# A change to a kernel

A Trainium2 kernel in Tile for eight cores. Each change is traced through the code before it is run; then its result is given, and at the end why.

## The inputs

From the reference program:

~~~python
D_MODEL = 1024
BATCH = 1
SEQ = 512
DEPTH = 1
GRID_W = 64
CTX_LEN = 256
EPS = 1e-6
S5_WIDTH = 512
S5_GROUP = 16
S5_GROUPS = S5_WIDTH // S5_GROUP
S5_STATE = 64
S5_DT_MIN = 1e-3
S5_DT_MAX = 1e-1
S5_MAX_RE = -1e-4
DA_HEADS = 4
DA_HEAD_DIM = 64
DA_V_DIM = 2 * DA_HEAD_DIM
DA_QK_WIDTH = DA_HEADS * 2 * DA_HEAD_DIM
DA_WIDTH = DA_HEADS * DA_V_DIM
Q_BLOCK = 128
ROPE_THETA = 10000.0
ROPE_PAIRS = DA_HEAD_DIM // 4
IN_SPLITS = (S5_WIDTH, S5_WIDTH + DA_QK_WIDTH, S5_WIDTH + 2 * DA_QK_WIDTH,
             S5_WIDTH + 2 * DA_QK_WIDTH + DA_WIDTH,
             S5_WIDTH + 2 * DA_QK_WIDTH + DA_WIDTH + D_MODEL)
IN_COLS = S5_WIDTH + 2 * DA_QK_WIDTH + DA_WIDTH + 2 * D_MODEL
N_EXPERTS = 16
EC_CAPACITY = 2
D_EXPERT = 2048
kernel_name = 'hybrid_s5_diffattn_ecmoe_dit_layer'
~~~

The reference program's inputs, by name, type and shape, before any split over the cores:

~~~text
x: bfloat16 [1, 512, 1024]
c: bfloat16 [1, 1024]
ctx: bfloat16 [1, 256, 1024]
c_ctx: bfloat16 [1024]
w_ada: bfloat16 [1, 1024, 6144]
b_ada: bfloat16 [1, 6144]
norm_pre_mix: bfloat16 [1, 1024]
norm_post_mix: bfloat16 [1, 1024]
norm_pre_ffn: bfloat16 [1, 1024]
norm_post_ffn: bfloat16 [1, 1024]
w_in: bfloat16 [1, 1024, 4096]
s5_lam_re: bfloat16 [1, 2, 32, 64]
s5_lam_im: bfloat16 [1, 2, 32, 64]
s5_log_dt: bfloat16 [1, 2, 32]
s5_b_re: bfloat16 [1, 2, 32, 64, 16]
s5_b_im: bfloat16 [1, 2, 32, 64, 16]
s5_c_re: bfloat16 [1, 2, 32, 16, 64]
s5_c_im: bfloat16 [1, 2, 32, 16, 64]
s5_d: bfloat16 [1, 512]
w_glu: bfloat16 [1, 512, 512]
da_lambda: bfloat16 [1, 4, 64]
da_subln: bfloat16 [1, 128]
w_proj_a: bfloat16 [1, 512, 1024]
w_proj_b: bfloat16 [1, 512, 1024]
w_out: bfloat16 [1, 1024, 1024]
w_router: bfloat16 [1, 1024, 16]
w_exp_gate: bfloat16 [1, 16, 1024, 2048]
w_exp_up: bfloat16 [1, 16, 1024, 2048]
w_exp_down: bfloat16 [1, 16, 2048, 1024]
~~~

## The kernel

This version passes the check below. Parts that the changes do not touch are left out, as marked.

~~~python
import numpy as np
import concourse.bass as bass
import concourse.tile as tile
from concourse import mybir
A = mybir.AluOpType
ACT = mybir.ActivationFunctionType
BF = mybir.dt.bfloat16
F16 = mybir.dt.float16
F32 = mybir.dt.float32
I32 = mybir.dt.int32
X = mybir.AxisListType.X
SYNC = lambda: mybir.DependencyInfo(mybir.DependencyClass.Sync, mybir.DependencyReason.DATA)
RG = [list(range(8))]
ALL = ("core_a", "core_b", "hbm")
TWO_PI = 6.2831845
MAGIC = 12582912.0
EPS = 1e-6
T = 8
NC_CTX = 32
NC_LAT = 64
NCH = 96
C_ID, C_PM, C_REV, C_IOTA, C_REP, C_MASK, C_SEL = 0, 128, 256, 352, 448, 576, 580
NCA = 708
C_COS, C_SIN = NCA, NCA + 768
NCONST = NCA + 1536
NFRESH = 2
NX = 15
def input_shard_spec():
    return {
        "w_ada": (None, None, ALL),
        "b_ada": (None, ALL),
        "s5_lam_re": (None, None, ALL, None),
# ... lines 33 to 43 left out
def _consts():
    c = np.zeros((128, NCONST), np.float64)
    c[:, C_ID:C_ID + 128] = np.eye(128)
    p = np.arange(128)
# ... lines 48 to 60 left out
    row, col = tok // 64, tok % 64
# ... lines 62 to 70 left out
    c[:16, C_REP:C_REP + 128] = np.tile(np.eye(16), (1, 8))
    c[:8, C_MASK:C_MASK + 4] = np.tile(np.eye(4), (2, 1))
    c[:8, C_SEL:C_SEL + 128] = np.repeat(np.eye(2), 4, 0).repeat(64, 1)
    return c.astype(np.float16)
def kernel(tc, ins, outs):
    nc = tc.nc
    V, S, G, PE = nc.vector, nc.scalar, nc.gpsimd, nc.tensor
    pid = nc.partition_id()
    half = pid % 2
    head = pid // 2
    cst_d = nc.inline_tensor(_consts(), name="kconst")
    from contextlib import ExitStack
    es = ExitStack()
    with es:
        wp = es.enter_context(tc.sbuf_pool(name="wp", bufs=1))
        keep = es.enter_context(tc.sbuf_pool(name="keep", bufs=1))
        pp = es.enter_context(tc.psum_pool(name="pp", bufs=8))
        mid_cm = tc.sbuf_pool(name="mid", bufs=1)
        mid = mid_cm.__enter__()
        wo = mid.tile([128, 8, 1024], BF, name="wo")
        wpb = mid.tile([128, 4, 1024], BF, name="wpb")
# ... lines 92 to 95 left out
        def bank(shape, dt=F32):
            return pp.tile(shape, dt, name="bank", tag="bank")
        ccs = []
        def open_cc(outs_, n):
            close_cc()
            cm = tc.collective(replica_groups=RG, shared_outs=[o[:] for o in outs_], sems=n)
            cc = cm.__enter__()
            ccs.append((cm, cc, list(cc.sems)))
        def close_cc():
            while ccs:
                ccs.pop()[0].__exit__(None, None, None)
        def gather(out_t, in_t, rearr=None, rep=None, sizes=None):
            _, cc, sems = ccs[-1]
            r = sems.pop(0)
            kw = dict(rearrange=rearr) if rearr else dict(repeat=rep)
            inc = cc.remote_dma_broadcast_einops(out_t[:], in_t[:], remote_sem=r, sizes=sizes, **kw)
            cc.wait_inc(r, inc, acquire=[out_t[:]])
        hM = wp.tile([128, 8, 8, 96], F16, name="hM", tag="hM")
        mod = keep.tile([128, 8, 12], F32, name="mod")
        open_cc([hM, mod], 2)
        ET = mybir.EngineType
        ms = tc.manual_schedule(engines={ET.DVE, ET.Activation, ET.PE, ET.Pool, ET.SP})
        ms.__enter__()
        spid = nc.sync.partition_id()
        PRc = early.tile([16, 128], BF, name="PRc")
        S.dma_start(out=PRc[0:8, :], in_=ins["c"][0].rearrange("(k p) -> k p", p=128))
        S.dma_start(out=PRc[8:16, :], in_=ins["c_ctx"].rearrange("(k p) -> k p", p=128))
        cst = keep.tile([128, NCA], F16, name="cst")
        csb = early.tile([128, NCONST - NCA], F16, name="csb")
        xt = early.tile([96, 1024], BF, name="xt")
        xv = ins["x"][0].rearrange("(c s) d -> c s d", s=8)
        cv = ins["ctx"][0].rearrange("(c s) d -> c s d", s=8)
        nc.sync.dma_start(out=xt[0:32, :], in_=cv[:, bass.ds(spid, 1), :].rearrange("c s d -> c (s d)"))
        nc.sync.dma_start(out=xt[32:96, :], in_=xv[:, bass.ds(spid, 1), :].rearrange("c s d -> c (s d)"))
        nc.sync.dma_start(out=cst[:], in_=cst_d[:, 0:NCA])
        PRl = early.tile([16, 128], BF, name="PRl")
        for i, n in enumerate(["s5_lam_re", "s5_lam_im"]):
            S.dma_start(out=PRl[8 * i:8 * i + 8, 0:64], in_=ins[n][0].rearrange("d g p -> (d g) p"))
        wada = wp.tile([128, 8, 768], BF, name="wada", tag="wada")
        wada_v = ins["w_ada"][0].rearrange("(k p) f -> p k f", p=128)
        for i in range(4):
            nc.sync.dma_start(out=wada[:, 2 * i:2 * i + 2, :], in_=wada_v[:, 2 * i:2 * i + 2, :])
        xh = keep.tile([128, 512], BF, name="xh")
        ldt = early.tile([128, 8], BF, name="ldt")
        G.dma_start(out=ldt[:], in_=ins["s5_log_dt"].rearrange("o d g -> o (d g)").broadcast_to([128, 8]))
        T1 = early.tile([128, 8, 16], BF, name="T1")
        T2 = early.tile([128, 8, 16], BF, name="T2")
        G.dma_start(out=T1[0:64], in_=ins["s5_b_re"][0].rearrange("d g p h -> p (d g) h"))
        G.dma_start(out=T1[64:128], in_=ins["s5_b_im"][0].rearrange("d g p h -> p (d g) h"))
        CN = early.tile([128, 3, 64], BF, name="CN")
        G.dma_start(out=CN[:, 0, :], in_=ins["s5_c_re"][0].rearrange("d g h p -> (d g h) p"))
        G.dma_start(out=CN[:, 1, :], in_=ins["s5_c_im"][0].rearrange("d g h p -> (d g h) p"))
        PR = early.tile([38, 128], BF, name="PR")
        G.dma_start(out=PR[32:38, :], in_=ins["b_ada"][0].rearrange("(k p) -> k p", p=128))
        for i, n in enumerate(["norm_pre_mix", "norm_post_mix", "norm_pre_ffn", "norm_post_ffn"]):
            G.dma_start(out=PR[8 * i:8 * i + 8, :], in_=ins[n][0].rearrange("(k p) -> k p", p=128))
        dl = early.tile([128, 256], BF, name="dl")
        d16 = early.tile([16, 4], BF, name="d16")
        sub = early.tile([128, 1], BF, name="sub")
        with nc.allow_non_contiguous_dma(reason="tiny"):
            G.dma_start(out=d16[:], in_=ins["s5_d"].rearrange("o (g h) -> (o h) g", h=16))
            G.dma_start(out=sub[:], in_=ins["da_subln"].rearrange("o p -> p o"))
        G.dma_start(out=dl[:], in_=ins["da_lambda"].rearrange("o a b -> o (a b)").broadcast_to([128, 256]))
        for j in range(2):
            nc.sync.dma_start(out=xh[64 * j:64 * j + 64, :], in_=xv[:, bass.ds(spid, 1), 512 * j:512 * j + 512].rearrange("c s d -> c (s d)"))
        win_v = ins["w_in"][0].rearrange("(k p) f -> p k f", p=128)
        win = wp.tile([128, 8, 704], BF, name="win", tag="win")
        wu, wk, wq, wv = win[:, :, 0:64], win[:, :, 64:192], win[:, :, 192:320], win[:, :, 320:448]
        wg = win[:, :, 448:704]
        wglu = early.tile([128, 4, 512], BF, name="wglu", tag="wglu")
        wgluP = early.tile([128, 4, 4, 8, 16], BF, name="wgluP")
        wpa = mid.tile([128, 4, 1024], BF, name="wpa")
        wr = keep.tile([128, 8, 16], BF, name="wr")
        issued = []
        nc.sync.dma_start(out=wu, in_=win_v[:, :, bass.ds(pid * 64, 64)])
        nc.sync.dma_start(out=wk, in_=win_v[:, :, bass.ds(head * 128 + 1024, 128)])
        def load_mixer_weights(after):
            first = nc.sync.dma_start(out=wq, in_=win_v[:, :, bass.ds(head * 128 + 512, 128)])
            tc.add_manual_dep(first.ins, after.ins.name, SYNC(), reason="behind the row exchange")
            nc.sync.dma_start(out=csb[0:64], in_=cst_d[0:64, NCA:NCONST])
            nc.sync.dma_start(out=wv, in_=win_v[:, :, bass.ds(head * 128 + 1536, 128)])
            nc.sync.dma_start(out=wg, in_=win_v[:, :, bass.ds(pid * 256 + 2048, 256)])
            for r in range(8):
                nc.sync.dma_start(out=wglu[16 * r:16 * r + 16], in_=ins["w_glu"][0, 64 * r:64 * r + 64].rearrange("(q p) f -> p q f", p=16))
            for r in range(8):
                nc.sync.dma_start(out=wpa[16 * r:16 * r + 16], in_=ins["w_proj_a"][0, 64 * r:64 * r + 64].rearrange("(q p) f -> p q f", p=16))
            nc.sync.dma_start(out=wr[:], in_=ins["w_router"][0].rearrange("(k p) f -> p k f", p=128))
            wpb_v = ins["w_proj_b"][0].rearrange("(k p) f -> p k f", p=128)
            wo_v = ins["w_out"][0].rearrange("(k p) f -> p k f", p=128)
            for i in range(4):
                issued.append(nc.sync.dma_start(out=wpb[:, i], in_=wpb_v[:, i]))
            for i in range(8):
                issued.append(nc.sync.dma_start(out=wo[:, i], in_=wo_v[:, i]))
        chunks = []
        dvs = []
        for e in range(2):
            gv = ins["w_exp_gate"][0, e].rearrange("(k p) f -> p k f", p=128)
            uv = ins["w_exp_up"][0, e].rearrange("(k p) f -> p k f", p=128)
            dv = ins["w_exp_down"][0, e].rearrange("(k p) f -> p k f", p=128)
            for i in range(8):
                chunks.append((("g", e, i), gv[:, :, 256 * i:256 * i + 256]))
                chunks.append((("u", e, i), uv[:, :, 256 * i:256 * i + 256]))
            dvs.append(dv)
        for c in range(4):
            for e in range(2):
                for h in range(2):
                    chunks.append((("d", e, c, h), dvs[e][:, 8 * h:8 * h + 8, 256 * c:256 * c + 256]))
        wt = {}
        st = dict(nxt=0, done=0)
        groups = [("f%d" % i, 1) for i in range(NFRESH)] + [("wada", 3), ("GX", 1), ("MM", 1), ("s5a", 4), ("AA", 1), ("win", 3), ("hM", 3)]
        groups += [("x%d" % i, 1) for i in range(NX)]
        ring = []
        n0 = 0
        prev = {}
        while n0 < 48:
            for tag, sz in groups:
                if n0 >= 48:
                    break
                sz_ = min(sz, 48 - n0)
                ring.append((tag, sz_, n0, prev.get(tag, 0)))
                n0 += sz_
                prev[tag] = n0
        gi = [0]
        def stream_until(tag=None):
            while gi[0] < len(ring):
                tg_, sz, first, need = ring[gi[0]]
                if st["done"] < need:
                    return
                t = (xp if tg_[0] == "x" else wp).tile([128, dict(groups)[tg_], 8, 256], BF, name="w_" + tg_, tag=tg_)
                for i in range(sz):
                    key, src = chunks[first + i]
                    for kh in range(2):
                        d = nc.sync.dma_start(out=t[:, i, 4 * kh:4 * kh + 4], in_=src[:, 4 * kh:4 * kh + 4])
                        if len(issued) >= 4:
                            tc.add_manual_dep(d.ins, issued[-4].ins.name, SYNC(), reason="throttle")
                        issued.append(d)
                    wt[key] = t[:, i]
                gi[0] += 1
                if tg_ == tag:
                    return
        def stream(n):
            st["done"] += n
            stream_until()
        def sm(name, shape=(128, 8), dt=F32):
            return early.tile(list(shape), dt, name=name)
        GX = wp.tile([128, 8, 15, 16], F16, name="GX", tag="GX")
        ones = keep.tile([128, 128], BF, name="ones")
        V.memset(ones[:], 1.0)
        hpi = keep.tile([128, 1], F32, name="hpi")
        V.memset(hpi[:], float(np.pi / 2))
        V.memset(GX[:], 0.0)
        idh = cst[:, C_ID:C_ID + 128]
        iota = cst[:, C_IOTA:C_IOTA + 96]
        idb = keep.tile([128, 128], BF, name="idb")
        V.tensor_copy(idb[:], idh)
        idf = keep.tile([128, 128], F32, name="idf")
        G.tensor_copy(idf[:], idh)
        def rsqrt(jobs, scale, pool, e=EPS):
            ts = [[pool.tile(shape, F32, name=nm + c) for c in ("x", "xa", "y", "t")] for _, shape, nm in jobs]
# ... lines 255 to 269 left out
        def root(src, pool, nm, eps_col):
            q_ = pool.tile([128, 1], F32, name=nm + "q")
            r_ = pool.tile([128, 1], F32, name=nm)
            S.activation(q_[:], src, ACT.Sqrt, scale=1.0 / 1024, bias=epc[:, eps_col:eps_col + 1])
            V.reciprocal(r_[:], q_[:])
            return r_
        junk = keep.tile([128, 1], F32, name="junk")
        epc = keep.tile([128, 2], F32, name="epc")
# ... lines 278 to 281 left out
        th = early.tile([128, 16], F32, name="th")
        S.activation(th[:], psP[:], ACT.Tanh, scale=0.5)
        V.tensor_scalar(th[:], th[:], 0.5, 0.5, op0=A.mult, op1=A.add)
        sl = early.tile([128, 8, 2], F16, name="sl")
# ... lines 286 to 294 left out
        ssq = early.tile([96, 1], F32, name="ssq")
        xn = tmp.tile([96, 1024], F16, name="xn", bufs=1, tag="ou1v")
# ... lines 297 to 300 left out
        def frac(out_, in_, t_):
            V.tensor_scalar(t_, in_, MAGIC, MAGIC, op0=A.add, op1=A.subtract)
            V.tensor_tensor(out_, in_, t_, op=A.subtract)
# ... lines 304 to 316 left out
        s5a = wp.tile([128, 5, 8, 96], F32, name="s5a", tag="s5a")
# ... lines 318 to 321 left out
        xn2 = tmp.tile([96, 1024], F16, name="xn2", bufs=1, tag="ou2v")
# ... lines 323 to 332 left out
        ho = early.tile([128, 8, 96], F16, name="ho")
        V.tensor_copy(ho[:, 0:4], pT[:, 0:4])
        S.copy(ho[:, 4:8], pT[:, 4:8])
        gather(hM, ho, rep="R p k c -> S p R k c")
        V.tensor_scalar(T2[0:64], T1[64:128], -1.0, None, op0=A.mult)
        V.tensor_copy(T2[64:128], T1[0:64])
# ... lines 339 to 353 left out
        S.activation(early.tile([128, 1], F32, name="pre")[:], hpi[:], ACT.Tanh)
        psB = bank([128, 38], BF)
        PE.transpose(psB[:], PR[:], idb[0:38, 0:38])
        prm = keep.tile([128, 38], F32, name="prm")
        nw = prm[:, 0:32].rearrange("p (n k) -> p n k", n=4)
        psA = bank([128, 6, 2])
        for i in range(6):
            for k in range(8):
                PE.matmul(psA[:, i, :], wada[:, k, 128 * i:128 * i + 128], sl[:, k, :], start=k == 0, stop=k == 7)
        V.tensor_copy(prm[:], psB[:])
        mo = early.tile([128, 6, 2], F32, name="mo")
        mocp = V.tensor_tensor(mo[:], psA[:], prm[:, 32:38].unsqueeze(2).broadcast_to([128, 6, 2]), op=A.add)
        load_mixer_weights(mocp)
        stream_until("f%d" % (NFRESH - 1))
        gather(mod, mo[:].rearrange("p i v -> p (i v)"), rep="R p f -> S p R f")
        G.tensor_copy(R8[:], mg[:, :, 8:9].broadcast_to([128, 8, 96]))
        G.memset(R8[:, :, 0:1], 0.0)
# ... lines 371 to 378 left out
        def outer(eng, dst, d, LA, BA, LB, BB, op2):
            sfx = "g" if eng is G else "v"
            u1 = tmp.tile([128, 4, 8, 16], F32, name="ou1" + sfx, bufs=1, tag="ou1" + sfx)
            u2 = tmp.tile([128, 4, 8, 16], F32, name="ou2" + sfx, bufs=1, tag="ou2" + sfx)
            bl = lambda l: l.unsqueeze(3).broadcast_to([128, 4, 8, 16])
            bb = lambda t: t[:, 4 * d:4 * d + 4, :].unsqueeze(2).broadcast_to([128, 4, 8, 16])
            eng.tensor_tensor(u1[:], bl(LA), bb(BA), op=A.mult)
            eng.tensor_tensor(u2[:], bl(LB), bb(BB), op=A.mult)
            eng.tensor_tensor(dst, u1[:], u2[:], op=op2)
        Lrd = lambda d, sl_: Lr[:, 4 * d:4 * d + 4, sl_]
        Lid = lambda d, sl_: Li[:, 4 * d:4 * d + 4, sl_]
        dn = slice(7, None, -1)
        up = slice(0, 8)
        outer(G, GX[:, 4:8, 7:15, :], 1, Lrd(1, up), B1, Lid(1, up), B2, A.add)
        outer(V, GX[:, 0:4, 0:8, :], 0, Lrd(0, dn), B1, Lid(0, dn), B2, A.add)
# ... lines 394 to 406 left out
        sc1 = keep.tile([128, 8, 2], F32, name="sc1")
        for v in range(2):
            V.scalar_tensor_tensor(sc1[:, :, v], mv[:, 8:16, v], 1.0, nw[:, 0, :], op0=A.add, op1=A.mult)
        for k in range(8):
            V.tensor_scalar(hM[:, :, k, 32:96], hM[:, :, k, 32:96], sc1[:, k, 0:1], mv[:, k, 0:1], op0=A.mult, op1=A.add)
            if k % 4 == 1:
                V.tensor_scalar(hM[:, :, k, 0:32], hM[:, :, k, 0:32], sc1[:, k, 1:2], mv[:, k, 1:2], op0=A.mult, op1=A.add)
            else:
                S.activation(hM[:, :, k, 0:32], hM[:, :, k, 0:32], ACT.Identity, bias=mv[:, k, 1:2], scale=sc1[:, k, 1:2])
        pM = bank([128, 8, 128], F16)
        for q in range(8):
            o_ = 0 if q < 4 else 7
            PE.transpose(pM[:, q, :], GX[:, q, o_:o_ + 8, :].rearrange("p m h -> p (m h)"), idh)
        MM = wp.tile([128, 2, 8, 128], F16, name="MM", tag="MM")
        M1, M1s = MM[:, 0], MM[:, 1]
# ... lines 422 to 430 left out
        pD = bank([128, 4])
        PE.matmul(pD[:], cst[0:16, C_REP:C_REP + 128], d16[:], start=True, stop=True)
        AA = wp.tile([128, 2, 8, 8, 16], F16, name="AA", tag="AA")
        A1, A2 = AA[:, 0], AA[:, 1]
        kf = slice(1, 9)
        kr = slice(8, 0, -1)
        outer(G, A2[:, 0:4], 0, Lrd(0, kf), C2, Lid(0, kf), C1, A.subtract)
        outer(G, A2[:, 4:8], 1, Lrd(1, kr), C2, Lid(1, kr), C1, A.subtract)
# ... lines 439 to 445 left out
        tqC = early.tile([128, 8, 32], F16, name="tqC")
        tqS = early.tile([128, 8, 32], F16, name="tqS")
        G.tensor_copy(csb[64:128].bitcast(F32), csb[0:64].bitcast(F32))
        csv = csb[:].rearrange("p (v s c) -> p v s c", v=2, s=8)
        G.tensor_copy(tqC[:], csv[:, 0, :, bass.ds(half * 32 + 32, 32)])
        G.tensor_copy(tqS[:], csv[:, 1, :, bass.ds(half * 32 + 32, 32)])
        yall = mid.tile([128, 4, 64], F16, name="yall")
        ybr = mid.tile([128, 8, 32], F16, name="ybr")
        mtr = mid.tile([128, 8, 2, 64], F16, name="mtr")
        aff = keep.tile([128, 4, 2], F32, name="aff")
        hall = keep.tile([128, 4, 2, 512], BF, name="hall")
        open_cc([yall, mtr, ybr, aff, hall], 6)
        gmw = keep.tile([128, 8], F32, name="gmw")
        V.tensor_tensor(gmw[:], mv[:, 16:24, 0], nw[:, 1, :], op=A.mult)
        scf = keep.tile([128, 8], F32, name="scf")
        V.scalar_tensor_tensor(scf[:], mv[:, 32:40, 0], 1.0, nw[:, 2, :], op0=A.add, op1=A.mult)
        shf = keep.tile([128, 8], F32, name="shf")
        V.tensor_copy(shf[:], mv[:, 24:32, 0])
        gfw = keep.tile([128, 8], F32, name="gfw")
        V.tensor_tensor(gfw[:], mv[:, 40:48, 0], nw[:, 3, :], op=A.mult)
        pair = keep.tile([128, 128], F32, name="pair")
        G.tensor_tensor(pair[:].rearrange("p (a b) -> p a b", a=2), idf[:, 0:64].unsqueeze(1).broadcast_to([128, 2, 64]),
                        idf[:, 64:128].unsqueeze(1).broadcast_to([128, 2, 64]), op=A.add)
        W2 = mid.tile([128, 8, 16], F32, name="W2")
        W3 = keep.tile([128, 8, 16], F32, name="W3")
        shw = mid.tile([128, 8, 16], F32, name="shw")
        vecs = [(gmw, keep.tile([128, 512], F32, name="gmwb")), (scf, keep.tile([128, 512], F16, name="scfb")),
                (shf, keep.tile([128, 512], F16, name="shfb")), (gfw, keep.tile([128, 512], F16, name="gfwb"))]
        gmwb, scfb, shfb, gfwb = (v[1] for v in vecs)
        vrow = early.tile([8, 4, 128], F32, name="vrow")
        vhi = mid.tile([8, 5, 128], F16, name="vhi")
        def vec_rows():
            pVr = bank([8, 4, 128])
            for i, (vec, _) in enumerate(vecs):
                PE.transpose(pVr[:, i, :], vec[:], idf[:])
            S.copy(vrow[:], pVr[:])
            G.tensor_copy(vhi[:, 0:4], vrow[:])
            G.tensor_tensor(vhi[:, 4, :], vrow[:, 0, :], vhi[:, 0, :], op=A.subtract)
        vD = {}
        def spread_rows(i):
            vD[i] = mid.tile([8, 4, 128], F16, name="vD%d" % i)
            G.tensor_tensor(vD[i][:], vhi[:, i, :].unsqueeze(1).broadcast_to([8, 4, 128]),
                            cst[0:8, C_MASK:C_MASK + 4].unsqueeze(2).broadcast_to([8, 4, 128]), op=A.mult)
        def spread(i):
            pvb = bank([128, 512])
            parts = (0, 4) if i == 0 else (i,)
            for n, j in enumerate(parts):
                PE.matmul(pvb[:], cst[0:8, C_SEL:C_SEL + 128], vD[j][:].rearrange("p a b -> p (a b)"), start=n == 0, stop=n == len(parts) - 1)
            S.copy(vecs[i][1][:], pvb[:])
        def bk16(t):
            return t[:].unsqueeze(2).broadcast_to([128, 8, 16])
        def router_tables():
            G.tensor_tensor(W2[:], wr[:], bk16(scf), op=A.mult)
            G.tensor_tensor(W3[:], W2[:], bk16(gmw), op=A.mult)
            G.tensor_tensor(shw[:], wr[:], bk16(shf), op=A.mult)
        def warm(n):
            pw = bank([128, 512])
            for _ in range(n):
                PE.matmul(pw[:], idb[:], cst[:, 0:512], start=True, stop=True)
# ... lines 505 to 509 left out
        ut = early.tile([96, 4, 8, 16], F16, name="ut")
# ... lines 511 to 517 left out
        for g in range(4):
            src = ut[:, g].rearrange("c s h -> c (s h)")
            PE.transpose(pUT[:, g, :], src, idh[0:96, 0:96])
            PE.transpose(pUT[:, 4 + g, :], src, cst[0:96, C_REV:C_REV + 96])
        U = early.tile([128, 8, 96], F16, name="U")
        V.tensor_copy(U[:, 0:4], pUT[:, 0:4])
        V.tensor_copy(U[:, 4:8], pUT[:, 4:8])
        pXs = []
        for d in range(2):
            row = []
            for m in (M1, M1s):
                b_ = bank([128, 4, 96])
                for g in range(4):
                    q = 4 * d + g
                    PE.matmul(b_[:, g, :], m[:, q, :], U[:, q, :], start=True, stop=True)
                row.append(b_)
            pXs.append(row)
        Pc = early.tile([128, 8, 64], F16, name="Pc")
        Ps = early.tile([128, 8, 64], F16, name="Ps")
        fl = lambda t: t.rearrange("p q c -> p (q c)")
        for d in range(2):
            dsl = slice(4 * d, 4 * d + 4)
            V.tensor_tensor(gs[:, dsl], pXs[d][0][:], CT[:, dsl], op=A.mult)
            V.tensor_tensor(gx[:, dsl], pXs[d][1][:], ST[:, dsl], op=A.mult)
            V.tensor_tensor(gs[:, dsl], gs[:, dsl], gx[:, dsl], op=A.add)
            V.tensor_tensor_scan(fl(gx[:, dsl]), fl(R8[:, dsl]), fl(gs[:, dsl]), 0.0, op0=A.mult, op1=A.add)
            out_sl = slice(None) if d == 0 else slice(None, None, -1)
            V.tensor_tensor(Pc[:, dsl, out_sl], gx[:, dsl, 31:95], CT[:, dsl, 31:95], op=A.mult)
            V.tensor_tensor(Ps[:, dsl, out_sl], gx[:, dsl, 31:95], ST[:, dsl, 31:95], op=A.mult)
        raws = [early.tile([128, 384], F16, name="raw%d" % i) for i in range(3)]
# ... lines 548 to 555 left out
        S.copy(raws[2][:, 0:256].rearrange("p (s c) -> p s c", s=8), pq[:, :, bass.ds(half * 32, 32)])
        cosv = csb[:, 0:768]
        sinv = csb[:, 768:1536]
        kT = early.tile([128, 768], F16, name="kT")
        qT = early.tile([128, 256], F16, name="qT")
# ... lines 561 to 563 left out
        ras = [early.tile([128, 384], F16, name="ra%d" % i) for i in range(3)]
        rbs = [early.tile([128, 384], F16, name="rb%d" % i) for i in range(3)]
        def rot(i):
            n, dst, cs, sn = jobs[i]
            V.tensor_tensor(ras[i][:, 0:n], raws[i][:, 0:n], cs, op=A.mult)
            V.tensor_tensor(rbs[i][:, 0:n], raws[i][:, 0:n], sn, op=A.mult)
            psw = bank([128, 384])
            PE.matmul(psw[:, 0:n], idh, ras[i][:, 0:n], start=True, stop=False)
            PE.matmul(psw[:, 0:n], cst[:, C_PM:C_PM + 128], rbs[i][:, 0:n], start=False, stop=True)
            S.copy(dst, psw[:, 0:n])
        vt = early.tile([96, 8, 128], F16, name="vt")
        def values(i):
            pv = bank([96, 2, 128])
            for j in range(2):
                for k in range(8):
                    PE.matmul(pv[:, j, :], hM[:, 2 * i + j, k, :], wv[:, k, :], start=k == 0, stop=k == 7)
            S.copy(vt[:, 2 * i:2 * i + 2, :], pv[:])
        mts = early.tile([128, 8, 2, 64], F16, name="mts")
        def gates(j):
            pg = bank([128, 8, 64])
            for k in range(8):
                PE.matmul(pg[:], wg[:, k, 128 * j:128 * j + 128], hM[:, :, k, 32:96], start=k == 0, stop=k == 7)
            S.activation(mts[:, :, j, :], pg[:], ACT.Tanh, scale=0.5)
# ... lines 587 to 591 left out
        for g in range(4):
            for h in range(2):
                dst = pY[64 * h:64 * h + 64, :, g, :]
                hs_ = slice(64 * h, 64 * h + 64)
                PE.matmul(dst, U[:, g, 32:96], M3[:, g, hs_], start=True, stop=False)
                for d in range(2):
                    q = 4 * d + g
# ... lines 599 to 601 left out
        y2 = early.tile([128, 256], F32, name="y2")
# ... lines 603 to 605 left out
        e0 = early.tile([128, 4, 512], F16, name="e0", tag="wglu")
        E = [[e0[:, 2 * c:2 * c + 2, 0:384] for c in range(2)], [early.tile([128, 2, 384], F16, name="E1%d" % c)[:] for c in range(2)]]
        mx = early.tile([128, 4, 2], F32, name="mx")
        nmx = early.tile([128, 4], F32, name="nmx")
        rsum = early.tile([128, 4, 2], F32, name="rsum")
        scores = {}
        def score(qt, c):
            ps2 = [bank([128, 384]) for _ in range(2)]
            for hf in range(2):
                PE.matmul(ps2[hf][:], qT[64 * c:64 * c + 64, 128 * qt:128 * qt + 128], kT[64 * c:64 * c + 64, 384 * hf:384 * hf + 384], start=True, stop=True)
            scores[qt, c] = ps2
        def smax(qt, c):
            i = 2 * qt + c
            for hf in range(2):
                V.tensor_reduce(mx[:, i, hf:hf + 1], scores[qt, c][hf][:], axis=X, op=A.max)
            V.tensor_scalar(nmx[:, i:i + 1], mx[:, i, 0:1], mx[:, i, 1:2], -0.125, op0=A.max, op1=A.mult)
        def sexp(qt, c):
            i = 2 * qt + c
            for hf in range(2):
                S.activation(E[qt][c][:, hf, :], scores[qt, c][hf][:], ACT.Exp, scale=0.125, bias=nmx[:, i:i + 1], accum_out=rsum[:, i, hf:hf + 1])
# ... lines 626 to 628 left out
        sr = early.tile([128, 4], F32, name="sr")
        rr = early.tile([128, 4], F32, name="rr")
        rat = early.tile([128, 2], F32, name="rat")
        pd = [early.tile([128, 768], F16, name="pd%d" % i) for i in range(2)]
        pdT = [tmp.tile([96, 8, 128], F16, name="pdT%d" % i, bufs=1, tag="ou%dv" % (i + 1)) for i in range(2)]
        def combine(qt):
            sl_ = slice(2 * qt, 2 * qt + 2)
            V.tensor_tensor(sr[:, sl_], rsum[:, sl_, 0], rsum[:, sl_, 1], op=A.add)
            V.reciprocal(rr[:, sl_], sr[:, sl_])
            V.tensor_scalar(rat[:, qt:qt + 1], rr[:, 2 * qt + 1:2 * qt + 2], sr[:, 2 * qt:2 * qt + 1], nlam[:, 0:1], op0=A.mult, op1=A.mult)
            V.scalar_tensor_tensor(pd[qt][:].rearrange("p (a b) -> p a b", a=2), E[qt][1], rat[:, qt:qt + 1], E[qt][0], op0=A.mult, op1=A.add)
        def turn(qt):
            for h in range(2):
                pT_ = bank([96, 4, 128], F16)
                for i in range(4):
                    PE.transpose(pT_[:, i, :], pd[qt][:, 96 * (4 * h + i):96 * (4 * h + i) + 96], idh)
                (V.tensor_copy if h else S.copy)(pdT[qt][:, 4 * h:4 * h + 4], pT_[:])
        dlv = dl[:].rearrange("p (a b c) -> p a b c", a=2, b=2)
        V.tensor_tensor(lmt[:], dlv[:, :, 0, :], dlv[:, :, 1, :], op=A.mult)
# ... lines 648 to 652 left out
        ybt = early.tile([128, 2, 128], F16, name="ybt")
        os2 = early.tile([128, 2], F32, name="os2")
        pOs = []
        def weigh(qt):
            pO = bank([128, 128])
            for i in range(8):
                PE.matmul(pO[:], pdT[qt][:, i, :], vt[:, i, :], start=i == 0, stop=i == 7)
            o2 = tmp.tile([128, 128], BF, name="o2")
            S.activation(o2[:], pO[:], ACT.Square, scale=rr[:, 2 * qt:2 * qt + 1], accum_out=os2[:, qt:qt + 1])
            pOs.append(pO)
        def subnorm():
            rns = rsqrt([(os2[:, qt:qt + 1], [128, 1], "rn%d" % qt) for qt in range(2)], 1.0 / 128, tmp)
            for qt in range(2):
                V.tensor_scalar(ybt[:, qt, :], pOs[qt][:], rns[qt][:, 0:1], rr[:, 2 * qt:2 * qt + 1], op0=A.mult, op1=A.mult)
# ... lines 667 to 673 left out
        yg = early.tile([128, 4, 4, 16], F16, name="yg")
# ... lines 675 to 683 left out
        yT = early.tile([64, 2, 4, 64], F16, name="yT")
        V.tensor_copy(yT[:].rearrange("p a t c -> p t a c"), pYT[:])
        gather(yall, yT[:].rearrange("p a t c -> p (a t) c"), rearr="R (q p) S t -> S (R p) q t", sizes=dict(q=4))
        stream_until("AA")
        smax(1, 1)
# ... lines 689 to 695 left out
        stream_until("hM")
        gather(mtr, mts, rearr="R p S v t -> S p R v t")
        turn(1)
        weigh(0)
# ... lines 700 to 704 left out
        tz = mid.tile([128, 4, 64], F32, name="tz")
        S.activation(tz[:], pZ[:], ACT.Tanh, scale=0.25)
        ya = mid.tile([128, 4, 64], F16, name="ya")
        subnorm()
        xT = mid.tile([128, 8, 64], F32, name="xT")
# ... lines 710 to 713 left out
        onf = mid.tile([128, 64], F32, name="onf")
# ... lines 715 to 723 left out
        yb = mid.tile([128, 8, 32], F16, name="yb")
        V.tensor_scalar(yb[:].rearrange("p s c -> p (s c)"), pyb[:].rearrange("p a b -> p (a b)"), subw[:, 0:1], None, op0=A.mult)
        gather(ybr, yb, rearr="R p S t -> S p R t")
        V.scalar_tensor_tensor(ya[:], tz[:], 1.0, yall[:], op0=A.add, op1=A.mult)
        S.activation(junk[:], hpi[:], ACT.Sqrt)
        Lx = keep.tile([64, 2, 16], F32, name="Lx")
# ... lines 730 to 737 left out
        ma = mid.tile([128, 8, 64], F16, name="ma")
        V.scalar_tensor_tensor(ma[:], mtv[:, 0], 1.0, pat[:], op0=A.add, op1=A.mult)
        st1 = keep.tile([128, 2], F32, name="st1")
        st2 = keep.tile([128, 3], F32, name="st2")
        sqx = tmp.tile([128, 512], BF, name="sqx", bufs=1)
# ... lines 743 to 745 left out
        for k in range(8):
            for h in range(4):
                PE.matmul(pbt[:, k, :], wpb[:, h, 128 * k:128 * k + 128], ybr[:, 2 * h:2 * h + 2, :], start=h == 0, stop=h == 3)
        mb = mid.tile([128, 8, 64], F32, name="mb")
        m2 = mid.tile([128, 8, 64], F16, name="m2")
        for i in range(2):
            ks = slice(4 * i, 4 * i + 4)
            V.scalar_tensor_tensor(mb[:, ks], mtv[:, 1, ks], 1.0, pbt[:, ks], op0=A.add, op1=A.mult)
            V.scalar_tensor_tensor(m2[:, ks], ma[:, ks], 0.25, mb[:, ks], op0=A.mult, op1=A.add)
        pO2 = [bank([128, 256]) for _ in range(2)]
        for i in range(2):
            for k in range(8):
                for j in range(2):
                    o_ = 512 * j + 256 * i
                    PE.matmul(pO2[i][64 * j:64 * j + 64, :], m2[:, k, :], wo[:, k, o_:o_ + 256], start=k == 0, stop=k == 7)
        sq = keep.tile([128, 2, 256], BF, name="sq")
        for i in range(2):
            S.activation(sq[:, i], pO2[i][:], ACT.Square, accum_out=st1[:, i:i + 1])
        pOc = [bank([128, 4, 64]) for _ in range(2)]
        def oproj(i):
            for d in range(4):
                for k in range(8):
                    o_ = 128 * (4 * i + d)
                    PE.matmul(pOc[i][:, d, :], wo[:, k, o_:o_ + 128], m2[:, k, :], start=k == 0, stop=k == 7)
        oproj(0)
        pS1 = bank([128, 1])
        for i in range(2):
            PE.matmul(pS1[:], pair[:], st1[:, i:i + 1], start=i == 0, stop=i == 1)
        oproj(1)
        tmp_cm.__exit__(None, None, None)
        early_cm.__exit__(None, None, None)
        mid_cm.__exit__(None, None, None)
        late = es.enter_context(tc.sbuf_pool(name="late", bufs=1, reuse_waits="tile"))
        ysr = late.tile([128, 8, 256], BF, name="ysr")
        frs = [late.tile([128, 8, 128], BF, name="fr%d" % c) for c in range(3)]
        fss = [late.tile([128, 8, 128], BF, name="fs%d" % c) for c in range(3)]
        oas = [late.tile([128, 8, 256], BF, name="oa%d" % i) for i in range(2)]
        tm2 = es.enter_context(tc.sbuf_pool(name="tm2", bufs=2, reuse_waits="tile"))
        xp = es.enter_context(tc.sbuf_pool(name="xp", bufs=1, reuse_waits="tile"))
        stream_until("x%d" % (NX - 1))
        op = late.tile([128, 512], F32, name="op")
        jk = late.tile([128, 512], BF, name="jk")
        for i in range(2):
            cs = slice(256 * i, 256 * i + 256)
            V.tensor_tensor(op[:, cs], pO2[i][:], gmwb[:, cs], op=A.mult)
        r1 = root(pS1[:], late, "r1", 1)
        S.activation(sq[:].rearrange("p a b -> p (a b)"), op[:], ACT.Square, accum_out=st2[:, 2:3])
        V.scalar_tensor_tensor(jk[:], op[:], 2.0, xh[:], op0=A.mult, op1=A.mult, accum_out=st2[:, 1:2])
        oc32 = late.tile([128, 8, 64], F32, name="oc32")
        for i in range(2):
            S.copy(oc32[:, 4 * i:4 * i + 4], pOc[i][:])
        pS3 = bank([128, 3])
        PE.matmul(pS3[:], pair[:], st2[:], start=True, stop=True)
        s3 = late.tile([128, 3], F32, name="s3")
        V.tensor_copy(s3[:], pS3[:])
        s2 = late.tile([128, 1], F32, name="s2")
        V.tensor_scalar(s2[:], s3[:, 2:3], r1[:, 0:1], s3[:, 1:2], op0=A.mult, op1=A.add)
        V.tensor_scalar(s2[:], s2[:], r1[:, 0:1], s3[:, 0:1], op0=A.mult, op1=A.add)
        x1 = late.tile([128, 512], F32, name="x1")
# ... lines 805 to 807 left out
        for k in range(8):
            PE.matmul(pLo[:], oc32[:, k, :], W3[:, k, :], start=k == 0, stop=k == 7)
        lg = late.tile([64, 16], F32, name="lg")
        V.scalar_tensor_tensor(lg[:], pLo[:], r1[0:64, 0:1], Lx[:, 0, :], op0=A.mult, op1=A.add)
        V.scalar_tensor_tensor(lg[:], lg[:], r2[0:64, 0:1], Lx[:, 1, :], op0=A.mult, op1=A.add)
        lmx = late.tile([64, 1], F32, name="lmx")
        V.tensor_reduce(lmx[:], lg[:], axis=X, op=A.max)
        V.tensor_scalar(lmx[:], lmx[:], -1.0, None, op0=A.mult)
        af = late.tile([64, 16], F32, name="af")
        asum = late.tile([64, 1], F32, name="asum")
        S.activation(af[:], lg[:], ACT.Exp, bias=lmx[:, 0:1], accum_out=asum[:, 0:1])
        V.reciprocal(asum[:], asum[:])
        V.tensor_scalar(af[:], af[:], asum[:, 0:1], None, op0=A.mult)
        gather(aff, af, rearr="R (q p) (S e) -> S (R p) q e", sizes=dict(q=4))
        V.scalar_tensor_tensor(x1[:], op[:], r1[:, 0:1], xh[:], op0=A.mult, op1=A.add)
        h2 = late.tile([128, 512], F32, name="h2")
        hs = late.tile([128, 512], BF, name="hs")
        V.scalar_tensor_tensor(h2[:], x1[:], r2[:, 0:1], scfb[:], op0=A.mult, op1=A.mult)
        V.tensor_tensor(hs[:], h2[:], shfb[:], op=A.add)
        for j in range(2):
            gather(hall[:, :, j, :], hs[64 * j:64 * j + 64, :], rep="R (q p) f -> S (R p) q f", sizes=dict(q=4))
        rank = late.tile([128, 4, 2], F32, name="rank")
        iot64 = late.tile([128, 64], F32, name="iot64")
        V.tensor_copy(iot64[:], cst[:, C_IOTA:C_IOTA + 64])
        warm(4)
        oh = late.tile([128, 4, 2, 64], BF, name="oh")
        afh = late.tile([128, 4, 4], BF, name="afh")
        naf = late.tile([128, 4, 2], F32, name="naf")
        V.tensor_scalar(naf[:], aff[:], -1.0, None, op0=A.mult)
        pRs = []
        for e in range(2):
            pR = bank([128, 4, 128])
            for q in range(4):
                PE.transpose(pR[:, q, :], aff[:, q, e:e + 1].broadcast_to([128, 128]), idf[:])
            pRs.append(pR[:].rearrange("p q f -> p (q f)"))
        warm(12)
        for q in range(4):
            jk2 = tm2.tile([128, 512], BF, name="jk0")
            V.tensor_scalar(jk2[:], pRs[0], aff[:, q, 0:1], 0.0, op0=A.is_gt, op1=A.add, accum_out=rank[:, q, 0:1])
            jk2 = tm2.tile([128, 512], BF, name="jk1")
# ... lines 848 to 854 left out
        xs = late.tile([128, 8, 128], BF, name="xs")
        for kh in range(2):
            pXg = bank([128, 4, 128])
            for k4 in range(4):
                for q in range(4):
                    PE.matmul(pXg[:, k4, :], hall[:, q, kh, 128 * k4:128 * k4 + 128], oh[:, q].rearrange("p e s -> p (e s)"), start=q == 0, stop=q == 3)
            (V.tensor_copy if kh else S.copy)(xs[:, 4 * kh:4 * kh + 4, :], pXg[:])
        pG = bank([128, 4])
        for q in range(4):
# ... lines 864 to 867 left out
        gt = late.tile([128, 4], F32, name="gt")
        V.tensor_copy(gt[:], pG[:])
        gate = late.tile([128, 1], F32, name="gate")
        for e in range(2):
            ps = slice(64 * e, 64 * e + 64)
            V.tensor_scalar(gate[ps], gt[ps, e:e + 1], gt[ps, 2 + e:3 + e], 0.5, op0=A.add, op1=A.mult)
        sg = late.tile([128, 8, 64], BF, name="sg")
        V.tensor_copy(sg[:].rearrange("s r (q p) -> s q r p", q=4), pOT[:].rearrange("s q (r p) -> s q r p", r=8))
        sgr = late.tile([128, 8, 64], BF, name="sgr")
        open_cc([sgr, *frs, ysr, *oas], 7)
        gather(sgr, sg, rearr="R p S t -> S p R t")
        hids = []
        for e in range(2):
            esl = slice(64 * e, 64 * e + 64)
            hid = late.tile([128, 16, 64], BF, name="hid%d" % e)
            hids.append(hid)
            for i in range(8):
                wg_, wu_ = wt[("g", e, i)], wt[("u", e, i)]
                pgt = bank([128, 2, 64])
                put = bank([128, 2, 64])
# ... lines 888 to 892 left out
                tt_ = tm2.tile([128, 2, 64], F32, name="tt_")
                S.activation(tt_[:], pgt[:], ACT.Tanh, scale=0.5)
                V.scalar_tensor_tensor(tt_[:], tt_[:], 1.0, pgt[:], op0=A.add, op1=A.mult)
                V.tensor_tensor(hid[:, 2 * i:2 * i + 2, :], tt_[:], put[:], op=A.mult)
        yss = [late.tile([128, 256], BF, name="ys%d" % c) for c in range(4)]
        for c in range(4):
            py = bank([128, 256])
            order = [(e, f) for f in range(16) for e in range(2)] if c < 3 else [(e, f) for e in range(2) for f in range(16)]
            for e, f in order:
                if True:
                    PE.matmul(py[64 * e:64 * e + 64, :], hids[e][:, f, :], wt[("d", e, c, f // 8)][:, f % 8, :], start=f == 0, stop=f == 15)
            stream(4)
            V.tensor_scalar(yss[c][:], py[:], gate[:, 0:1], None, op0=A.mult)
            if c == 3:
                gather(ysr, yss[c], rep="R p f -> S p R f")
                continue
            for i in range(2):
                pfs = bank([128, 4, 128])
                for r in range(4):
                    for h in range(2):
                        PE.matmul(pfs[64 * h:64 * h + 64, r, :], sg[:, 4 * i + r, :], yss[c][:, 128 * h:128 * h + 128], start=True, stop=True)
                (V.tensor_copy if i else S.copy)(fss[c][:, 4 * i:4 * i + 4, :], pfs[:])
            gather(frs[c], fss[c], rearr="R p S t -> S p R t")
        S.activation(junk[:], hpi[:], ACT.Sqrt)
        Fg = late.tile([128, 512], F32, name="Fg")
        sf = late.tile([128, 2], F32, name="sf")
        for c in range(4):
            ps, cs = slice(64 * (c // 2), 64 * (c // 2) + 64), slice(256 * (c % 2), 256 * (c % 2) + 256)
            pF = bank([128, 256])
            if c == 3:
                for r in range(8):
                    PE.matmul(pF[ps, :], sgr[:, r, :], ysr[:, r, :], start=r == 0, stop=r == 7)
            else:
                for h in range(2):
                    for r in range(8):
                        PE.matmul(pF[ps, 128 * h:128 * h + 128], idb[:, 64 * h:64 * h + 64], frs[c][:, r, :], start=r == 0, stop=r == 7)
            fq = tm2.tile([128, 256], BF, name="fq")
            S.activation(fq[ps, :], pF[ps, :], ACT.Square, accum_out=sf[ps, c % 2:c % 2 + 1])
            V.tensor_tensor(Fg[ps, cs], pF[ps, :], gfwb[ps, cs], op=A.mult)
        pSf = bank([128, 1])
        for i in range(2):
# ... lines 934 to 936 left out
        oo = late.tile([128, 2, 256], BF, name="oo")
        for i in range(2):
            cs = slice(256 * i, 256 * i + 256)
            V.scalar_tensor_tensor(oo[:, i, :], Fg[:, cs], rf[:, 0:1], x1[:, cs], op0=A.mult, op1=A.add)
            gather(oas[i], oo[:, i, :], rep="R p f -> S p R f")
        close_cc()
        for i in range(2):
            S.dma_start(out=ov[0, i], in_=oas[i][0:64])
            nc.sync.dma_start(out=ov[1, i], in_=oas[i][64:128])
        ms.__exit__(None, None, None)
~~~

## The check

Each version is built for the chip and then run in the instruction-level simulator with its race detector on. The run must end, and the outputs must be finite and agree with the reference within bounds. A version can fail by a data race, a semaphore race, a deadlock, NaN or inf, wrong values, a read of memory that it has not written, or a refusal by the build. The simulator fills memory that was never written with NaN and refuses most reads of bytes that still belong to an earlier tile. Tile gives a tile its slot at its first write; tiles of one tag take their slots in the order in which the code first writes them, while other ready work may be reordered; a deadlock over slots is found when the kernel is built.

## Change 1, to the kernel above

~~~diff
--- before.py
+++ after.py
@@ -116,24 +116,25 @@
         ET = mybir.EngineType
         ms = tc.manual_schedule(engines={ET.DVE, ET.Activation, ET.PE, ET.Pool, ET.SP})
         ms.__enter__()
+        cst = keep.tile([128, NCA], F16, name="cst")
+        nc.sync.dma_start(out=cst[:], in_=cst_d[:, 0:NCA])
+        wada = wp.tile([128, 8, 768], BF, name="wada", tag="wada")
+        wada_v = ins["w_ada"][0].rearrange("(k p) f -> p k f", p=128)
+        nc.sync.dma_start(out=wada[:, 0:2, :], in_=wada_v[:, 0:2, :])
         spid = nc.sync.partition_id()
         PRc = early.tile([16, 128], BF, name="PRc")
         S.dma_start(out=PRc[0:8, :], in_=ins["c"][0].rearrange("(k p) -> k p", p=128))
         S.dma_start(out=PRc[8:16, :], in_=ins["c_ctx"].rearrange("(k p) -> k p", p=128))
-        cst = keep.tile([128, NCA], F16, name="cst")
         csb = early.tile([128, NCONST - NCA], F16, name="csb")
         xt = early.tile([96, 1024], BF, name="xt")
         xv = ins["x"][0].rearrange("(c s) d -> c s d", s=8)
         cv = ins["ctx"][0].rearrange("(c s) d -> c s d", s=8)
         nc.sync.dma_start(out=xt[0:32, :], in_=cv[:, bass.ds(spid, 1), :].rearrange("c s d -> c (s d)"))
         nc.sync.dma_start(out=xt[32:96, :], in_=xv[:, bass.ds(spid, 1), :].rearrange("c s d -> c (s d)"))
-        nc.sync.dma_start(out=cst[:], in_=cst_d[:, 0:NCA])
         PRl = early.tile([16, 128], BF, name="PRl")
         for i, n in enumerate(["s5_lam_re", "s5_lam_im"]):
             S.dma_start(out=PRl[8 * i:8 * i + 8, 0:64], in_=ins[n][0].rearrange("d g p -> (d g) p"))
-        wada = wp.tile([128, 8, 768], BF, name="wada", tag="wada")
-        wada_v = ins["w_ada"][0].rearrange("(k p) f -> p k f", p=128)
-        for i in range(4):
+        for i in range(1, 4):
             nc.sync.dma_start(out=wada[:, 2 * i:2 * i + 2, :], in_=wada_v[:, 2 * i:2 * i + 2, :])
         xh = keep.tile([128, 512], BF, name="xh")
         ldt = early.tile([128, 8], BF, name="ldt")
@@ -169,23 +170,23 @@
         issued = []
         nc.sync.dma_start(out=wu, in_=win_v[:, :, bass.ds(pid * 64, 64)])
         nc.sync.dma_start(out=wk, in_=win_v[:, :, bass.ds(head * 128 + 1024, 128)])
+        nc.sync.dma_start(out=csb[0:64], in_=cst_d[0:64, NCA:NCONST])
+        nc.sync.dma_start(out=wr[:], in_=ins["w_router"][0].rearrange("(k p) f -> p k f", p=128))
         def load_mixer_weights(after):
             first = nc.sync.dma_start(out=wq, in_=win_v[:, :, bass.ds(head * 128 + 512, 128)])
             tc.add_manual_dep(first.ins, after.ins.name, SYNC(), reason="behind the row exchange")
-            nc.sync.dma_start(out=csb[0:64], in_=cst_d[0:64, NCA:NCONST])
             nc.sync.dma_start(out=wv, in_=win_v[:, :, bass.ds(head * 128 + 1536, 128)])
             nc.sync.dma_start(out=wg, in_=win_v[:, :, bass.ds(pid * 256 + 2048, 256)])
+            wpb_v = ins["w_proj_b"][0].rearrange("(k p) f -> p k f", p=128)
+            wo_v = ins["w_out"][0].rearrange("(k p) f -> p k f", p=128)
+            big = [(wpb[:, i], wpb_v[:, i]) for i in range(4)] + [(wo[:, i], wo_v[:, i]) for i in range(8)]
             for r in range(8):
                 nc.sync.dma_start(out=wglu[16 * r:16 * r + 16], in_=ins["w_glu"][0, 64 * r:64 * r + 64].rearrange("(q p) f -> p q f", p=16))
-            for r in range(8):
                 nc.sync.dma_start(out=wpa[16 * r:16 * r + 16], in_=ins["w_proj_a"][0, 64 * r:64 * r + 64].rearrange("(q p) f -> p q f", p=16))
-            nc.sync.dma_start(out=wr[:], in_=ins["w_router"][0].rearrange("(k p) f -> p k f", p=128))
-            wpb_v = ins["w_proj_b"][0].rearrange("(k p) f -> p k f", p=128)
-            wo_v = ins["w_out"][0].rearrange("(k p) f -> p k f", p=128)
-            for i in range(4):
-                issued.append(nc.sync.dma_start(out=wpb[:, i], in_=wpb_v[:, i]))
-            for i in range(8):
-                issued.append(nc.sync.dma_start(out=wo[:, i], in_=wo_v[:, i]))
+                o_, i_ = big.pop(0)
+                issued.append(nc.sync.dma_start(out=o_, in_=i_))
+            for o_, i_ in big:
+                issued.append(nc.sync.dma_start(out=o_, in_=i_))
         chunks = []
         dvs = []
         for e in range(2):
@@ -777,6 +778,7 @@
         mid_cm.__exit__(None, None, None)
         late = es.enter_context(tc.sbuf_pool(name="late", bufs=1, reuse_waits="tile"))
         ysr = late.tile([128, 8, 256], BF, name="ysr")
+        ysh = [ysr[0:64], ysr[64:128]]
         frs = [late.tile([128, 8, 128], BF, name="fr%d" % c) for c in range(3)]
         fss = [late.tile([128, 8, 128], BF, name="fs%d" % c) for c in range(3)]
         oas = [late.tile([128, 8, 256], BF, name="oa%d" % i) for i in range(2)]
@@ -874,7 +876,7 @@
         sg = late.tile([128, 8, 64], BF, name="sg")
         V.tensor_copy(sg[:].rearrange("s r (q p) -> s q r p", q=4), pOT[:].rearrange("s q (r p) -> s q r p", r=8))
         sgr = late.tile([128, 8, 64], BF, name="sgr")
-        open_cc([sgr, *frs, ysr, *oas], 7)
+        open_cc([sgr, *frs, *ysh, *oas], 8)
         gather(sgr, sg, rearr="R p S t -> S p R t")
         hids = []
         for e in range(2):
@@ -896,16 +898,19 @@
                 V.tensor_tensor(hid[:, 2 * i:2 * i + 2, :], tt_[:], put[:], op=A.mult)
         yss = [late.tile([128, 256], BF, name="ys%d" % c) for c in range(4)]
         for c in range(4):
-            py = bank([128, 256])
+            pys = [bank([128, 256]) for _ in range(1 if c < 3 else 2)]
+            py = pys[0]
             order = [(e, f) for f in range(16) for e in range(2)] if c < 3 else [(e, f) for e in range(2) for f in range(16)]
             for e, f in order:
-                if True:
-                    PE.matmul(py[64 * e:64 * e + 64, :], hids[e][:, f, :], wt[("d", e, c, f // 8)][:, f % 8, :], start=f == 0, stop=f == 15)
+                PE.matmul(pys[e % len(pys)][64 * e:64 * e + 64, :], hids[e][:, f, :], wt[("d", e, c, f // 8)][:, f % 8, :], start=f == 0, stop=f == 15)
             stream(4)
+            if c == 3:
+                for e in range(2):
+                    ps = slice(64 * e, 64 * e + 64)
+                    V.tensor_scalar(yss[c][ps], pys[e][ps], gate[ps, 0:1], None, op0=A.mult)
+                    gather(ysh[e], yss[c][ps], rep="R p f -> S p R f")
+                continue
             V.tensor_scalar(yss[c][:], py[:], gate[:, 0:1], None, op0=A.mult)
-            if c == 3:
-                gather(ysr, yss[c], rep="R p f -> S p R f")
-                continue
             for i in range(2):
                 pfs = bank([128, 4, 128])
                 for r in range(4):
@@ -920,8 +925,10 @@
             ps, cs = slice(64 * (c // 2), 64 * (c // 2) + 64), slice(256 * (c % 2), 256 * (c % 2) + 256)
             pF = bank([128, 256])
             if c == 3:
-                for r in range(8):
-                    PE.matmul(pF[ps, :], sgr[:, r, :], ysr[:, r, :], start=r == 0, stop=r == 7)
+                for e in range(2):
+                    es_ = slice(64 * e, 64 * e + 64)
+                    for r in range(8):
+                        PE.matmul(pF[ps, :], sgr[es_, r, :], ysh[e][:, r, :], start=e == 0 and r == 0, stop=e == 1 and r == 7)
             else:
                 for h in range(2):
                     for r in range(8):
~~~

### Trace

1. The hunks, in diff order.
   - Hunk 1: the `cst` load and the first quarter of the `wada` load move ahead of `spid`, and the remaining loop becomes `range(1, 4)`. Tiles: `cst` (keep) and `wada` (wp, tag "wada").
   - Hunk 2: the `csb[0:64]` and `wr` loads leave `load_mixer_weights` and are issued after `wk`. `wglu`, `wpa`, `wpb` and `wo` loads are interleaved, with `issued` filled from `big`.
   - Hunk 3: `ysh = [ysr[0:64], ysr[64:128]]`.
   - Hunk 4: `open_cc` lists both halves and takes 8 semaphores instead of 7.
   - Hunk 5: for `c == 3`, two banks `pys`, two half-partition gatings and two gathers.
   - Hunk 6: the final sum for `c == 3` becomes 16 matmuls with K=64, over `sgr[es_]` and `ysh[e]`, into `pF[ps, :]`.

2. Hunk 1: does every slice of `wada` still get written once? The lone DMA writes `0:2`. The loop with i=1,2,3 writes `2:4`, `4:6` and `6:8`, so all eight k are covered. `wada_v` is defined before both uses. `cst` is written in full from `cst_d`, which is created near the top of `kernel`. Neither DMA uses `spid`. The first writer of tag "wada" is still this tile, and `w_wada` comes later from `stream_until`. The move closes.

3. Hunk 2: are `csb` and `wr` written before they are read? `csb` is allocated in hunk 1's region and `wr = keep.tile(...)` stands above `issued = []`. Both DMAs precede `G.tensor_copy(csb[64:128].bitcast(F32), csb[0:64].bitcast(F32))` and `router_tables` in program order, so Tile records the read after write. The manual dependency on `mocp` was attached only to `first`, the `wq` load. Moving the other two ahead of it removes queue position behind that wait, but neither destination has an earlier reader in the printed lines.

4. Hunk 2: does the interleaving lose a load or change the throttle? `big` has 4 + 8 = 12 entries. Trips r=0..3 pop `wpb` 0..3, and r=4..7 pop `wo` 0..3. The tail loop issues `wo` 4..7. `issued` therefore has 12 entries ending in `wo` 4..7, as before.
   The first throttled stream DMA depends on `issued[-4]`, which is `wo[:, 4]` in both versions. All such dependencies point backwards on the same queue, so no cycle arises. `o_` and `i_` are local to the function, so later `o_` uses are untouched. `wglu` and `wpa` each still receive rows 16r to 16r+15 for r=0..7.

5. Hunks 3 and 4: do the semaphores match the gathers? After `open_cc(..., 8)` the `sems.pop(0)` calls are: `sgr` 1, `frs[0..2]` 3, `ysh[0..1]` 2, `oas[0..1]` 2. The total is 8, one per gather, so no two broadcasts share one.
   The helper calls `o[:]` and `out_t[:]`, and an access pattern can be indexed that way: `gather(hall[:, :, j, :], hs[64 * j:64 * j + 64, :], ...)` already passes patterns on both sides. The shapes are [64,256] in and [64,8,256] out under "R p f -> S p R f", consistent for each half. Partition counts agree (64 and 64), and the two halves do not overlap.

6. Hunk 5: which banks are written and read? For c=0,1,2 `len(pys)` is 1, so `e % 1` is 0 and every matmul goes to `py`, as before. For c=3, e=0 writes `pys[0][0:64]` and e=1 writes `pys[1][64:128]`.
   The gating reads exactly those halves: `pys[e][ps]` with `gate[ps, 0:1]` into `yss[c][ps]`, all starting at partition 64e. No unwritten PSUM half is read. Order within c=3 is all f of e=0, then all of e=1, so each group runs start f=0 to stop f=15. Separate banks also keep the vector read of e=0 away from the PE writes of e=1.
   The tag "bank" has 8 slots; the earlier `py` and `pfs` tiles have readers already issued, so one more bank creates no wait on later work. `stream(4)` is still called once per c.

7. Hunk 5: does the `continue` skip anything needed? The old path also gathered and continued before the `pfs` work. `yss[3]` is read only by its gathers, each half after its own write. This closes on `gather(ysh[e], yss[c][ps], ...)` following its `V.tensor_scalar`.

8. Hunk 6, arithmetic: the old sum contracted partitions 0..127 of `sgr[:, r]` with `ysr[:, r]` over 8 r. The new one contracts 0..63 for e=0, then 64..127 for e=1. Start is true only at e=0, r=0 and stop only at e=1, r=7. That is one accumulation group of 16 terms with the same total, if executed serially.

9. Hunk 6, array placement: at c=3, `c // 2` is 1, so `ps` is 64:128 and the output is `pF[64:128, :]`, 256 fp32 columns (1 KiB) in one bank, quadrants 2 and 3. For e=0 the stationary and moving operands are on partitions 0..63: row tile 0. For e=1 they are on partitions 64..127: row tile 64. Both use column tile 64. The old matmuls had K=128 and occupied every row group, so no two sat in different row tiles.

10. Can the e=0, r=7 matmul and the e=1, r=0 matmul be in flight together? They are adjacent on PE:
    `PE.matmul(pF[ps, :], sgr[es_, r, :], ysh[e][:, r, :], ...)`.
    The only new wait between them is the one for `ysh[1]`, which concerns arrival of remote data, not completion of the previous matmul. If that data is already there, nothing separates them. Tile gives two TensorE instructions on one bank queue order only, with row tiles named as the exception that needs separate PSUM tiles.
    The Trainium skill (TensorE page) says that matmuls in different row groups run concurrently, about 4 ns apart. Their in-order start and end therefore does not keep their writes apart.

11. Does the shared bank matter when both belong to one accumulation? The Trainium skill (PSUM page) states that different row tiles may not access one PSUM bank at the same time, that software must synchronise them, and that such writes into one bank and quadrant raise `PSUM_COLLISION` at four or more fp32 columns. Here there are 256 columns and identical quadrants. Accumulating into the same group gives no exemption.

12. Does another printed place already keep row tiles apart? `score` uses `qT[64 * c:64 * c + 64, ...]` with row tiles 0 and 64, but each c and each half takes its own `bank([128, 384])`. The column tiles in `py` and `pfs` have K=128 and different output partitions, which the same page permits. Hunk 6 alone puts two row tiles in one bank among the printed lines.

13. Weighing: the load moves, throttle, semaphore count and split gating close. The remaining fault is the unordered pair of PE writes into `pF[64:128]` at the change from e=0 to e=1. The run should reach the final sum without an earlier fault, and the detector is expected to report a PSUM bank conflict there. The uncertainty is whether it models row-tile concurrency.

Verdict before the run: it fails with a data race (chance of passing: 19 in 100).

### Result

The version failed with a data race.

~~~text
concourse.bass_interp.WorkerRaceCondition: Worker process crashed during simulation: 1 (exit code 1), 4 (exit code 1), 6 (exit code 1), 7 (exit code 1), 8 (exit code 1)
Worker 1 raised bass_rust.PsumBankConflict: PSUM bank conflict (core 0): PE WRITE(bank_2536) and the earlier PE WRITE(bank_2536) both use PSUM bank 6, partitions 64-95, and nothing orders them: the earlier instruction is PE instruction #2867 and engine PE is only synchronized with PE instructions through #2755. PSUM collision: two Tensor Engine matmuls from different row tiles (stationary operands at SBUF partitions 0 and 64, tiling mode 64x64) write the same PSUM bank quadrant (partitions 64-127 and 64-127) without ordering. The PE array runs different row tiles of one tiling mode concurrentl [cut]
Prior Instruction I-2544 :  PE Matmult out=[dt.float32@bank_2536_set+16384:[[256, 64], [1, 256]]] in=[dt.bfloat16@ysr_1381_set+1792:[[2048, 64], [1, 256]], dt.bfloat16@sgr_1608_set+448:[[512, 64], [1, 64]]] start_tensor_calc=False stop_tensor_calc=False tile_size=(64, 64) tile_position=(0, 64) ldweights=False  layer=timed_kernel
Current Instruction I-2545 :  PE Matmult wait:S[DMAHOSTGEN0_88]>=80 out=[dt.float32@bank_2536_set+16384:[[256, 64], [1, 256]]] in=[dt.bfloat16@ysr_1381_set+131072:[[2048, 64], [1, 256]], dt.bfloat16@sgr_1608_set+32768:[[512, 64], [1, 64]]] start_tensor_calc=False stop_tensor_calc=False tile_size=(64, 64) tile_position=(64, 64) ldweights=False  layer=timed_kernel
Prior Instruction Traceback:
File "kernel.py", line 931, in kernel
PE.matmul(pF[ps, :], sgr[es_, r, :], ysh[e][:, r, :], start=e == 0 and r == 0, stop=e == 1 and r == 7)
~~~

## Trying a fix

Steps 9 to 11 found this fault. The prior write I-2544 is e=0, r=7 at tile_position (0, 64); the current I-2545 is e=1, r=0 at (64, 64). Both write bank_2536, PSUM bank 6, partitions 64-127. Each row tile needs its own bank, then an elementwise add. The message is cut.

~~~diff
--- before.py
+++ after.py
@@ -926,8 +926,11 @@
             pF = bank([128, 256])
             if c == 3:
+                pFs = [pF, bank([128, 256])]
                 for e in range(2):
                     es_ = slice(64 * e, 64 * e + 64)
                     for r in range(8):
-                        PE.matmul(pF[ps, :], sgr[es_, r, :], ysh[e][:, r, :], start=e == 0 and r == 0, stop=e == 1 and r == 7)
+                        PE.matmul(pFs[e][ps, :], sgr[es_, r, :], ysh[e][:, r, :], start=r == 0, stop=r == 7)
+                S.copy(Fg[ps, cs], pFs[0][ps, :])
+                V.tensor_tensor(Fg[ps, cs], pFs[1][ps, :], Fg[ps, cs], op=A.add)
             else:
                 for h in range(2):
@@ -935,6 +938,7 @@
                         PE.matmul(pF[ps, 128 * h:128 * h + 128], idb[:, 64 * h:64 * h + 64], frs[c][:, r, :], start=r == 0, stop=r == 7)
             fq = tm2.tile([128, 256], BF, name="fq")
-            S.activation(fq[ps, :], pF[ps, :], ACT.Square, accum_out=sf[ps, c % 2:c % 2 + 1])
-            V.tensor_tensor(Fg[ps, cs], pF[ps, :], gfwb[ps, cs], op=A.mult)
+            fsum = Fg[ps, cs] if c == 3 else pF[ps, :]
+            S.activation(fq[ps, :], fsum, ACT.Square, accum_out=sf[ps, c % 2:c % 2 + 1])
+            V.tensor_tensor(Fg[ps, cs], fsum, gfwb[ps, cs], op=A.mult)
         pSf = bank([128, 1])
         for i in range(2):
~~~

Row tiles 0 and 64 now write separate live banks, each with its own eight-term group. ScalarE copies the first sum, VectorE adds the second, and the Square and the product read that total; Tile orders the in-place reuse. Fg serves as scratch, so SBUF does not grow, and one more of the eight bank slots has only earlier readers to wait for. The main risk is a fault after this sum that the first run never reached. Chance of passing: 88 in 100.

The patched version passed the check.

The run confirms that a separate bank for each half removes the unordered pair and that the check's outputs still agree; the patched version was not run on a chip. The patch cures the fault and keeps the split gathers, and the e=0 matmuls still need only the first half of `ysr`. It gives up the single 16-term accumulation group in PSUM: a ScalarE copy and a VectorE add into `Fg` now form the total. No other printed place needs mending.

## Why change 1 failed

The rule that decides the case is in the message and in the Trainium skill's PSUM page: different row tiles of one tiling mode may not write one PSUM bank and quadrant unordered. A wait for remote data that does not imply completion of the previous matmul does not order one matmul after another. Before the change each matmul of this sum had K=128 and used the full row range, so no two lay in different row tiles.

A chip would likely report the collision too: the page measured error 1004 at four or more fp32 columns per matmul, and here there are 256 (this kernel was not run on a chip).

The trace in hindsight. The forecast was right, and by the true cause. Step 10 decided it by placing the conflict at the change from e=0 to e=1; steps 9 and 11 supplied the row tiles and the rule, and all three hold. The result settles the doubt in step 13: the detector does model row-tile concurrency. The verdict rested on no left-out line. The trace named no second fault, and the patched version showed none.

To carry over. When a full-height contraction is split into partition halves that accumulate into one PSUM region, work out the row tile of each half from its start partition. Two different row tiles of one tiling mode writing one bank quadrant, at the same columns or at others, need either separate PSUM tiles or an ordering that PE queue order does not give.
